# A change to a kernel

A Trainium2 kernel in raw Bass. Each change is traced through the code before it is run; then its result is given, and at the end why.

## The inputs

From the reference program:

~~~python
D_MODEL = 1024
BATCH = 1
SEQ = 256
DEPTH = 2
HEAD_DIM = 64
A_HEADS = 8
A_KV = 2
B_HEADS = 8
B_KV = 2
C_HEADS = 16
D_FF = 2816
GRID_W = 64
Q_BLOCK = 128
WINDOW = 128
NA_KH = 8
NA_KW = 16
ROPE_THETA = 10000.0
EPS = 1e-6
EVEN_IN = (A_HEADS + 2 * A_KV + B_HEADS + 2 * B_KV) * HEAD_DIM
EVEN_OUT = (A_HEADS + B_HEADS) * HEAD_DIM
ODD_IN = 3 * C_HEADS * HEAD_DIM
ODD_OUT = C_HEADS * HEAD_DIM
NEG_INF = -1e30
DEPTH_2 = 1
N_ATTN_HEADS = 8
ATTN_HEAD_DIM = 64
ATTN_WIDTH = N_ATTN_HEADS * ATTN_HEAD_DIM
N_REC_HEADS = 4
REC_HEAD_DIM = 128
REC_WIDTH = N_REC_HEADS * REC_HEAD_DIM
D_MIX = ATTN_WIDTH + REC_WIDTH
IN_COLS = 3 * ATTN_WIDTH + N_ATTN_HEADS + 4 * REC_WIDTH
CONV_WIDTH = 3
FOX_BLOCK = 128
HGRN_CHUNK = 64
LN_EPS = 1e-5
RMS_EPS = 1e-6
DEEPNORM_ALPHA = (2.0 * DEPTH_2) ** 0.25
DEEPNORM_BETA = (8.0 * DEPTH_2) ** -0.25
_drawn_inputs = setup_inputs
def setup_inputs(seed=0):
    out = dict(first_inputs(seed))
    for name, value in second_inputs(seed + 1).items():
        if name != "x":
            out[name + "_2"] = value
    return out
def setup_inputs(seed=0):
    import zlib
    import numpy as np
    out = dict(_drawn_inputs(seed))
    spreads = {}
    factors = {'a_q_norm': 6.509,
     'a_k_norm': 7.196,
     'b_sink': 8.0,
     'c_rel_bias': 3.087,
     'fox_f_bias_2': 4.666,
     'fox_norm_g_2': 3.433,
     'hgrn_norm_g_2': 6.089,
     'ln_mix_b_2': 2.846,
     'conv_b_2': 8.0,
     'ln_ffn_b_2': 2.737}
    for name, (base, spread) in spreads.items():
        noise = np.random.default_rng([zlib.crc32(name.encode()), seed]).standard_normal(out[name].shape)
        drawn = base * np.exp(spread * noise) if base else spread * noise
        out[name] = __import__('jax').numpy.asarray(drawn.astype(out[name].dtype))
    for name, factor in factors.items():
        out[name] = (out[name] * factor).astype(out[name].dtype)
    return out
~~~

## The kernel

This version passes the check below. Parts that the changes do not touch are left out, as marked.

~~~python
from contextlib import ExitStack
import numpy as np
import concourse.bass as bass
from concourse import mybir
F32 = mybir.dt.float32
F32R = mybir.dt.float32r
I32 = mybir.dt.int32
U32 = mybir.dt.uint32
ACT = mybir.ActivationFunctionType
ALU = mybir.AluOpType
AX_X = mybir.AxisListType.X
P = 128
S = 256
TB = S // P
DM = 1024
KC = DM // P
FF = 2816
UNIT = 2048
RING = 3
# ... lines 20 to 25 left out
HD = 64
SCALE = HD ** -0.5
GRID_W = 64
NA_KW = 16
# ... lines 30 to 34 left out
C_IDENT = 0
# ... lines 36 to 42 left out
def constant_table():
# ... lines 44 to 66 left out
    first = np.clip(c - NA_KW // 2, 0, GRID_W - NA_KW)
# ... lines 68 to 76 left out
        for part in range(2):
# ... lines 78 to 82 left out
def build(nc, io, out):
    ctx = ExitStack()
    with ctx:
# ... lines 86 to 91 left out
        def sem(name):
            return ctx.enter_context(nc.semaphore(name))
        raw = [sb(f"raw{n}", [P, UNIT]) for n in range(RING)]
        w_hi = [sb(f"w_hi{n}", [P, UNIT], F32R) for n in range(RING)]
        w_lo = [sb(f"w_lo{n}", [P, UNIT], F32R) for n in range(RING)]
        X = sb("x_tok", [P, TB, DM])
# ... lines 98 to 129 left out
        PS = ctx.enter_context(nc.psum_tensor("ps", [P, 8, 512], F32))
        ident = consts[:, C_IDENT:C_IDENT + P]
# ... lines 132 to 203 left out
        w_landed = [sem(f"w_landed{n}") for n in range(RING)]
        w_hi_ready = sem("w_hi_ready")
        w_lo_ready = sem("w_lo_ready")
# ... lines 207 to 222 left out
        def split_hi(act, n, i=0):
# ... lines 224 to 226 left out
            act.wait_ge(w_landed[slot], 16 * i + 16 * loads(n))
            if n >= RING:
                act.wait_ge(w_released, 3 * i + (n - RING + 1))
            act.activation(w_hi[slot][:, :], raw[slot][:, :], ACT.Copy).then_inc(w_hi_ready, 1)
        def split_lo(dve, n, i=0):
            if isinstance(i, int) and n + 3 * i >= TOTAL_UNITS:
                return
            slot = n % RING
            dve.wait_ge(w_hi_ready, 3 * i + (n + 1))
            dve.tensor_tensor(w_lo[slot][:, :], raw[slot][:, :], w_hi[slot][:, :].bitcast(F32),
                              ALU.subtract).then_inc(w_lo_ready, 1)
# ... lines 238 to 261 stand in the diff
                sp.wait_ge(w_lo_ready, 3 * i + (n - RING + 1))
            sp.dma_start(view(raw[slot]), src).then_inc(w_landed[slot], 16)
        def feat_view(w):
            return w[:, :].rearrange("p (k n) -> p k n", k=KC)
# ... lines 266 to 273 left out
        def load_ranges(sp, n, w, half, cols):
            slot = n % RING
            sp.wait_ge(w_lo_ready, n - RING + 1)
            for a, col in enumerate(cols):
                sp.dma_start(tok_view(raw[slot])[:, :, 256 * a:256 * a + 256],
                             w[half * 512:(half + 1) * 512, col:col + 256].rearrange("(k p) n -> p k n", p=P))\
                  .then_inc(w_landed[slot], 16)
        def down_src(w, row):
            return w[bass.ds(row, 256), :].rearrange("(k p) n -> p k n", p=P)
        def three(mm, o, ahi, alo, bhi, blo, first, last):
            mm(o, ahi, bhi, start=first, stop=False)
# ... lines 285 to 287 left out
        def feat_unit(pe, n, bank, i=0, ready=None, between=None, parts=(0, 1)):
            slot = n % RING
            if 0 in parts:
                pe.wait_ge(w_lo_ready, 3 * i + (n + 1))
            for t in parts:
                if between is not None and t == 1:
                    between(pe)
                for k in range(KC):
                    if ready is not None and t == 0:
                        ready(pe, k)
                    a, b = feat_view(w_hi[slot]), feat_view(w_lo[slot])
# ... lines 299 to 303 left out
        def feat_unit_first(pe, n, bank, norm):
# ... lines 305 to 307 left out
            else:
                pe.wait_ge(w_lo_ready, n + 1)
            a, b = feat_view(w_hi[slot]), feat_view(w_lo[slot])
            for half in range(2):
                if n == 0 and half == 1:
                    pe.wait_ge(w_lo_ready, 1)
# ... lines 314 to 337 left out
        def wide_unit(pe, n, bank, i=0, between=None):
            slot = n % RING
            pe.wait_ge(w_hi_ready, 3 * i + (n + 1))
# ... lines 341 to 344 left out
            pe.wait_ge(w_lo_ready, 3 * i + (n + 1))
# ... lines 346 to 348 left out
        def wide_unit_first(pe, n, norm):
            slot = n % RING
            pe.wait_ge(w_lo_ready, n + 1)
# ... lines 352 to 362 left out
        def wide_unit_start(pe, norm):
            for half in range(2):
                ks = range(4 * half, 4 * half + 4)
                pe.wait_ge((start_hi, w_hi_ready)[half], 1)
# ... lines 367 to 370 left out
                pe.wait_ge((start_lo, w_lo_ready)[half], 1)
# ... lines 372 to 374 left out
        def wide_unit_halves(pe, n, norm):
            slot = n % RING
            pe.wait_ge(w_lo_ready, n + 1)
# ... lines 378 to 396 left out
        def feat_unit_halves(pe, n, bank, norm):
            slot = n % RING
            pe.wait_ge(w_lo_ready, n + 1)
# ... lines 400 to 421 left out
        def weight_fill(pe, n, count):
            slot = n % RING
            pe.wait_ge(w_lo_ready, n + 1)
            for _ in range(count):
                pe.matmul(PS[:, 3, :], w_hi[slot][:, 0:P], w_hi[slot][:, 0:512], start=True, stop=True)
        def tok_unit(pe, n, half, banks, ready=None, done=None, between=None, parts=(0, 1), src=None, off=0,
# ... lines 428 to 430 left out
            if 0 in parts:
                pe.wait_ge(w_lo_ready, n + 1)
# ... lines 433 to 447 left out
        def tok_quarters(pe, n, banks, ready, src, pos, phase, order, done):
            slot = n % RING
            hi, lo = src
            if 0 in pos:
                pe.wait_ge(w_lo_ready, n + 1)
# ... lines 453 to 464 left out
        def down_unit(pe, n, first, last_unit, i=0, between=None):
            hi, lo = (gu_last_hi, gu_last_lo) if last_unit else (gu_hi, gu_lo)
            slot = n % RING
            pe.wait_ge(w_lo_ready, 3 * i + (n + 1))
# ... lines 469 to 502 left out
        class LateNorm:
# ... lines 504 to 514 left out
            def x_wait(self, eng, q):
                if self.at:
                    eng.wait_ge(self.x_ready, 4 * self.at - 4 + q + 1)
                else:
                    eng.wait_ge(x_in[QUARTERS[q][1]], 16)
# ... lines 520 to 523 left out
            def pe_turn(self, pe, q):
                tb, half = QUARTERS[q]
                self.x_wait(pe, q)
                if self.banks[q] in self.banks[:q]:
                    pe.wait_ge(self.lo, 16 * self.at + 4 * self.banks.index(self.banks[q]) + 4)
                for k in range(4):
                    kk = 4 * half + k
                    m = pe.transpose(self.sums(q, k), X[:, tb, kk * P:(kk + 1) * P], ident)
                m.then_inc(self.turned, 1)
            def ready(self, pe, k):
                pe.wait_ge(self.lo, 16 * self.at + (5 + k if k < 4 else 9 + k))
            def act_square(self, act, q):
                tb, half = QUARTERS[q]
                self.x_wait(act, q)
                f = slice(half * 512, (half + 1) * 512)
                act.activation(XN[:, tb, f], X[:, tb, f], ACT.Square, scale=1.0 / 32.0,
                               accum_out=ss[:, 2 * half + tb:2 * half + tb + 1]).then_inc(self.square, 1)
            def act_hi(self, act, q):
                tb, half = QUARTERS[q]
                act.wait_ge(self.turned, 4 * self.at + q + 1)
                for k in range(4):
                    kk = 4 * half + k
                    m = act.activation(h_hi[:, kk, tb * P:(tb + 1) * P], self.sums(q, k), ACT.Copy,
                                       scale=self.gain_col(kk))
                m.then_inc(self.hi, 1)
# ... lines 549 to 554 left out
            def dve_lo(self, dve, q):
                tb, half = QUARTERS[q]
                dve.wait_ge(self.hi, 4 * self.at + q + 1)
                for k in range(4):
                    kk = 4 * half + k
                    at = slice(tb * P, (tb + 1) * P)
                    dve.scalar_tensor_tensor(h_lo[:, kk, at], self.sums(q, k), self.gain_col(kk),
                                             h_hi[:, kk, at].bitcast(F32), ALU.mult, ALU.subtract).then_inc(self.lo, 1)
# ... lines 563 to 577 left out
            def pe_wide(self, pe):
                self.wait_rs(pe)
                for tb in range(TB):
                    m = pe.transpose(PS[:, self.wide_bank, tb * P:(tb + 1) * P], rs_tok[:, tb:tb + 1].to_broadcast([P, P]), ident)
                m.then_inc(self.wide_turned, 1)
            def act_wide(self, act):
                act.wait_ge(self.wide_turned, self.wides)
                act.activation(rs_wide[:, :], PS[:, self.wide_bank, 0:S], ACT.Copy).then_inc(self.wide_ready, 1)
# ... lines 586 to 589 left out
        class Norm:
# ... lines 591 to 598 left out
            def pe_turn(self, pe, q):
                tb, half = QUARTERS[q]
                pe.wait_ge(self.normed, self.at * 4 + q + 1)
                for k in range(4):
                    kk = 4 * half + k
                    m = pe.transpose(PS[:, self.banks[q], k * P:(k + 1) * P], self.src[:, tb, kk * P:(kk + 1) * P], ident)
                m.then_inc(self.turned, 1)
# ... lines 606 to 634 left out
        class Ffn:
# ... lines 636 to 645 left out
            def __init__(self, at, name, wg, wu, wd, norm, after, conv=False):
                self.u0, self.b = first_unit[name], at * FF_STEPS
                self.wg, self.wu, self.wd, self.norm, self.conv = wg, wu, wd, norm, conv
                self.after, self.banks_before = after, 3 * at
                if conv:
# ... lines 651 to 654 left out
            def sp(self, sp):
                u = self.u0
                if u:
                    load_unit(sp, u, feat_src(self.wg, 0), feat_view)
                load_unit(sp, u + 1, feat_src(self.wu, 0), feat_view)
                load_unit(sp, u + 2, feat_src(self.wg, 256), feat_view)
                load_unit(sp, u + 3, feat_src(self.wu, 256), feat_view)
                load_unit(sp, u + 4, down_src(self.wd, 0), down_view)
                with sp.Fori(0, FF_STEPS - 2) as i:
                    load_unit(sp, u + 5, feat_src(self.wg, i * 256 + 512), feat_view, i)
                    load_unit(sp, u + 6, feat_src(self.wu, i * 256 + 512), feat_view, i)
                    load_unit(sp, u + 7, down_src(self.wd, i * 256 + 256), down_view, i)
                load_unit(sp, u + 3 * FF_STEPS - 1, down_src(self.wd, FF - 256), down_view)
            def pe(self, pe, following=None):
                u = self.u0
                if self.conv:
                    wide_unit_halves(pe, u, self.norm)
                    self.up(pe, u + 1, 1, 0, None)
                else:
                    if u == 0:
# ... lines 675 to 681 stand in the diff
                down_unit(pe, u + 4, True, False)
                with pe.Fori(0, FF_STEPS - 2) as i:
                    self.up(pe, u + 5, 0, i, i + 2)
                    self.up(pe, u + 6, 1, i, i + 2)
# ... lines 686 to 688 left out
                def turns(pe, q):
                    if q:
                        following.pe_turn(pe, q - 1)
                down_unit(pe, u + 3 * FF_STEPS - 1, False, True, between=None if following is None else turns)
                if following is not None:
                    following.pe_turn(pe, 2)
            def up(self, pe, n, which, i, free, between=None):
                if free is not None:
                    pe.wait_ge(self.gate_added if which == 0 else self.up_added, free + self.b)
                wide_unit(pe, n, 2 * which, i, between=between)
            def act_second_halves(self, act, which, at):
                act.wait_ge(w_released, self.u0 + 1 + which + at)
                o = (conv_u[:, which] if self.conv else (ffn_act, ffn_up)[which]).rearrange("p (t s) -> p t s", t=2)
                act.activation(o, PS[:, 2 * which:2 * which + 2, S:2 * S], ACT.Copy)                   .then_inc((self.gate_second, self.up_second)[which], 1)
            def add_halves(self, dve, which, i):
                dve.wait_ge((self.gate_second, self.up_second)[which], i + (self.b + 1))
                o = (conv_u[:, which] if self.conv else (ffn_act, ffn_up)[which]).rearrange("p (t s) -> p t s", t=2)
                dve.tensor_tensor(o, PS[:, 2 * which:2 * which + 2, 0:S], o, ALU.add)                   .then_inc((self.gate_added, self.up_added)[which], 1)
# ... lines 707 to 729 left out
                m.then_inc(self.a_conv if which == 0 else self.u_conv, 1)
            def act_step(self, act, i, first):
                u, r = self.u0, (0 if first else i - 1)
# ... lines 733 to 745 stand in the diff
                self.act_second_halves(act, 1, at_u)
                if self.conv:
                    self.conv_tap2(act, 1, i)
# ... lines 749 to 755 left out
                if not first and split_first:
                    split_hi(act, u + 6, i=r)
                act.wait_ge(self.gu_done, i + (self.b + 1))
                if not first and not last:
                    act.wait_ge(w_released, u + 3 * r + 5)
                hi = gu_last_hi if last else gu_hi[:, :, :]
                act.activation(hi, ffn_gu.rearrange("p (t s) -> p t s", t=2), ACT.Copy)\
# ... lines 763 to 765 left out
            def act(self, act):
                self.act_step(act, 0, True)
                self.act_step(act, 1, False)
                with act.Fori(1, FF_STEPS - 2) as i:
                    self.act_step(act, i + 1, False)
                self.act_step(act, FF_STEPS - 1, False)
# ... lines 772 to 779 stand in the diff
                    if first:
                        self.norm.wait_wide(dve)
                    dve.wait_ge(self.gate_added, i + (self.b + 1))
                    gate = ffn_act.rearrange("p (t s) -> p t s", t=2)
                    self.norm.scale(dve, gate, gate).then_inc(self.gate_scaled, 1)
                split_lo(dve, u + 3 if first else u + 5, i=r)
                self.add_halves(dve, 1, i)
                if self.conv:
# ... lines 788 to 790 left out
                    if not first:
                        dve.wait_ge(self.gulo_done, i + self.b)
                    dve.tensor_tensor(ffn_gu, ffn_act, ffn_up, ALU.mult).then_inc(self.gu_done, 1)
                else:
                    dve.wait_ge(self.up_added, i + (self.b + 1))
                    dve.wait_ge(self.act_done, i + (self.b + 1))
                    if not first:
# ... lines 798 to 801 left out
                if not first and split_first:
                    split_lo(dve, u + 6, i=r)
                dve.wait_ge(self.guhi_done, i + (self.b + 1))
                hi, lo = (gu_last_hi, gu_last_lo) if last else (gu_hi[:, :, :], gu_lo[:, :, :])
                dve.tensor_tensor(lo, ffn_gu.rearrange("p (t s) -> p t s", t=2), hi.bitcast(F32), ALU.subtract)\
                   .then_inc(self.gulo_done, 1)
                if not split_first:
                    split_lo(dve, u + 6, i=r)
            def dve(self, dve, then=None, following=None):
                self.dve_step(dve, 0, True)
                if not self.conv:
# ... lines 813 to 816 left out
                if not self.conv:
# ... lines 818 to 834 left out
        class OutProj:
# ... lines 836 to 839 left out
            def sp(self, sp):
                for j in range(4):
                    rows = j // 2 if self.passes is None else self.passes[j // 2][0]
# ... lines 843 to 885 left out
        class Proj:
# ... lines 887 to 926 left out
            def pe(self, pe, n, parts=(0, 1)):
# ... lines 928 to 940 left out
                elif isinstance(chunk, Proj.Feat):
                    feat_unit(pe, self.u0 + n, chunk.bank, ready=ready, parts=parts,
                              between=self.norm.pe_wide if self.feat_first and n == 1 else None)
                else:
                    tok_unit(pe, self.u0 + n, j, (chunk.bank, chunk.bank + 1), ready=ready, parts=parts,
                             between=turn if self.late and n == 0 else second_bank if j == 0 and second_free else None)
# ... lines 947 to 950 left out
            def act(self, act, n, split=True):
# ... lines 952 to 959 left out
                if self.late and isinstance(chunk, Proj.Feat):
                    act.wait_ge(self.dve_out, c + 1)
                    act.activation(chunk.out, chunk.scaled, ACT.Copy).then_inc(self.act_out, 1)
# ... lines 963 to 969 left out
                elif chunk.lo is not None:
                    act.activation(chunk.out, src, ACT.Copy).then_inc(self.act_out, 1)
                else:
                    act.activation(chunk.out[:, 0, :], src[:, 0, :], ACT.Copy).then_inc(self.act_out, 1)
            def dve(self, dve, n, split=True):
# ... lines 975 to 996 left out
                if chunk.lo is not None:
                    dve.tensor_tensor(chunk.lo, src, chunk.out.bitcast(F32), ALU.subtract).then_inc(self.dve_out, 1)
# ... lines 999 to 1006 left out
        class Attention:
# ... lines 1008 to 1080 left out
            def pe_turn(self, pe, g):
                pe.wait_ge(self.scaled, g + 1)
                self.pe_blocks(pe, g)
# ... lines 1084 to 1171 left out
            def act_turned(self, act, g):
# ... lines 1173 to 1176 left out
                act.activation(hi[:, 0:n], bank[:, 0:n], ACT.Copy).then_inc(self.pt_hi_ready, 1)
# ... lines 1178 to 1184 left out
            def halves(self, pair):
                for a in range(2):
                    rows = slice(a * HD, (a + 1) * HD)
# ... lines 1188 to 1196 left out
            def act_out(self, act, pair):
                act.wait_ge(self.out_ready, 2 * pair + 2)
                if self.outs is not None:
                    hi, _, src = self.outs(pair)
                    act.activation(hi, src, ACT.Copy).then_inc(self.hi, 1)
# ... lines 1202 to 1217 left out
            def dve_out(self, dve, pair):
                dve.wait_ge(self.hi, pair + 1)
                if self.outs is not None:
                    hi, lo, src = self.outs(pair)
                    dve.tensor_tensor(lo, src, hi.bitcast(F32), ALU.subtract).then_inc(self.lo, 1)
# ... lines 1223 to 1286 left out
        class EvenTurn:
# ... lines 1288 to 1310 left out
            def act_banded_q(self, act):
                self.unit_done(act, 1)
                self.proj.norm.wait_rs(act)
                act.activation(even_q_raw[:, 1, :], PS[:, 7, :], ACT.Copy, scale=rs_tok[:, 1:2]).then_inc(self.banded_q_in, 1)
# ... lines 1315 to 1319 left out
            def act_v(self, act):
                act.wait_ge(self.kv_in, TB)
                for twin in range(2):
                    act.activation(even_v_hi[:, :, :, twin], even_v_src, ACT.Copy).then_inc(self.v_hi, 1)
# ... lines 1324 to 1380 left out
            def pool_v(self, pool):
                for twin in range(2):
                    pool.wait_ge(self.v_hi, twin + 1)
                    pool.tensor_tensor(even_v_lo[:, :, :, twin], even_v_src, even_v_hi[:, :, :, twin].bitcast(F32),
                                       ALU.subtract).then_inc(self.v_lo, 1)
# ... lines 1386 to 1443 left out
            def pe_turn(self, pe, n):
                if n == 0:
                    pe.wait_ge(self.banded_q, 1)
                    pe.wait_ge(self.rotated, 1)
                elif n == 1:
                    pe.wait_ge(self.banded_k, 1)
                else:
                    pe.wait_ge(self.axial, TB)
                    pe.wait_ge(self.att.max_ready, 8)
                    pe.wait_ge(self.att.pt_lo_ready, 8)
                for slot in ((0, 1, 2, 3), (4,), (0, 1, 2, 3, 4))[n]:
                    bank = self.BANKS[slot // 2]
                    for tb in range(TB):
                        m = pe.transpose(PS[:, bank, (slot % 2) * S + tb * P:(slot % 2) * S + (tb + 1) * P],
                                         R[:, tb, slot * P:(slot + 1) * P], ident)
                    if slot % 2 or slot == 4:
                        m.then_inc(self.turned, 1)
# ... lines 1461 to 1467 left out
            def act_turn(self, act, n):
                for at, br, j in self.groups(n):
                    hi, _, src = self.place(br, j)
                    act.wait_ge(self.turned, at + 1)
                    act.activation(hi, src, ACT.Copy).then_inc(self.act_read, 1)
            def dve_turn(self, dve, n):
                for at, br, j in self.groups(n):
                    hi, lo, src = self.place(br, j)
                    dve.wait_ge(self.act_read, at + 1)
                    dve.tensor_tensor(lo, src, hi.bitcast(F32), ALU.subtract).then_inc(self.dve_read, 1)
# ... lines 1478 to 1490 left out
        def stats_of(dve, ready):
            def stats(q, tb, half):
                dve.wait_ge(ready, q + 1)
                dve.bn_stats(bn[:, tb, half, :], X[:, tb, half * 512:(half + 1) * 512]).then_inc(stats_done, 1)
            return stats
        def layer_norm(dve, at, g, b, rows_in, done, norm=None):
# ... lines 1497 to 1546 left out
        class FoxGates:
# ... lines 1548 to 1562 left out
            def pool_load(self, pool):
                pool.wait_ge(bias_masked, 1)
                pool.dma_start(wf, io["w_in_2"][0, :, FA:FA + 8].rearrange("(k p) n -> p k n", p=P)).then_inc(self.wf_in, 16)
# ... lines 1566 to 1570 left out
            def act_wf(self, act):
                act.wait_ge(self.wf_in, 16)
                act.wait_ge(self.wf_zero, 1)
                act.activation(self.groups(wf_hi), self.source(), ACT.Copy).then_inc(self.wf_hi, 1)
            def pool_wf(self, pool):
                pool.wait_ge(self.wf_hi, 1)
                pool.tensor_tensor(self.groups(wf_lo), self.source(), self.groups(wf_hi).bitcast(F32),
                                   ALU.subtract).then_inc(self.wf_lo, 1)
# ... lines 1579 to 1601 left out
            def pe_bias(self, pe, j, o):
                for tb, at in enumerate((0, S)):
                    n = (tb + 1) * P
                    for a in range(2):
                        rows = slice(64 * a, 64 * a + 40)
                        pe.matmul(o[a][:, at:at + n], fox_query[rows, tb * P:(tb + 1) * P], fox_key[rows, j, 0:n],
                                  start=tb == 0, stop=False, skip_group_check=True)
        class Recurrence:
# ... lines 1610 to 1628 left out
            def pool(self, pool):
                pool.memset(hg_st[:, :, :], 0.0).then_inc(self.st_zero, 1)
                pool.wait_ge(self.b_ready, 1)
                for n, m in enumerate((64,) + LEVELS):
# ... lines 1633 to 1643 left out
                    pool.tensor_tensor(d.rearrange("p (c w) -> p c w", w=w), b.rearrange("p (c w) -> p c w", w=w),
                                       ref.to_broadcast([P, 1024 // w, w]), ALU.subtract).then_inc(self.d_ready, 1)
# ... lines 1646 to 1663 left out
            def dve_gates(self, dve):
# ... lines 1665 to 1668 left out
                dve.tensor_tensor(hg_k, hg_k, hg_d, ALU.subtract).then_inc(self.k_arg, 1)
# ... lines 1670 to 1843 left out
        n_ffn1_0 = LateNorm(0, first_unit["ffn1_0"] + 1, 0, wides=1, **after_out)
# ... lines 1845 to 1869 left out
        def even_outs(pair):
            rows = slice((pair % 2) * HD, (pair % 2 + 1) * HD)
# ... lines 1872 to 1878 left out
        def odd_slot(g, slot, tokens):
            rows = slice((g % 2) * HD, (g % 2 + 1) * HD)
            return QK_hi[rows, slot, tokens], odd_lo(slice(slot, slot + 1))[rows, 0, tokens]
        def fox_part(g, slot, lo, tokens):
            rows = slice((g % 2) * HD, (g % 2 + 1) * HD)
# ... lines 1884 to 1896 left out
        att_fox = Attention("att_fox", 8,
                            lambda g, tb: fox_part(g, 0, fox_q_lo, slice(tb * P, (tb + 1) * P)),
                            lambda g: fox_part(g, 4, fox_k_lo, slice(0, S)),
# ... lines 1900 to 1902 left out
        even_in = Proj("even_in", io["even_w_in"][0], n_mix_0,
                       [Tok(768, 6, 0, None), Tok(512, 4, 0, None, ranges=(512, 1280)), Tok(0, 6, 0, None)])
        even_turn = EvenTurn(even_in, att_even)
        def odd_qk(first, j, bank, free):
            at = slice(first + 2 * j, first + 2 * j + 2)
            return Feat((first // 8) * DM + j * 256, bank, free, QK_hi[:, at, :], odd_lo(at), odd_scaled(at))
        def odd_v(c, bank, free):
            f = slice(c * 512, (c + 1) * 512)
            return Tok(2 * DM + c * 512, bank, free, V_hi[:, :, f], odd_v_lo[:, :, f])
        odd_in = Proj("odd_in", io["odd_w_qkv"][0], n_mix_1,
                      [odd_qk(0, 0, 6, 0), odd_qk(8, 0, 7, 0), odd_qk(0, 1, 6, 1), odd_qk(8, 1, 7, 2), odd_v(0, 4, 0),
                       odd_qk(0, 2, 6, 3), odd_qk(8, 2, 7, 4), odd_v(1, 6, (6, 7)), odd_qk(0, 3, 6, 8), odd_qk(8, 3, 7, 8)])
        def rec_feat(col, j, bank, free, slot, lo=None):
            at = slice(slot + 2 * j, slot + 2 * j + 2)
# ... lines 1917 to 1919 left out
        rec_in = Proj("rec_in", io["w_in_2"][0], n_emb,
# ... lines 1921 to 1928 left out
        ffn1_0 = Ffn(0, "ffn1_0", io["ffn1_w_gate"][0], io["ffn1_w_up"][0], io["ffn1_w_down"][0], n_ffn1_0, n_mix_0.x_ready)
        even_out = OutProj("even_out", io["even_w_out"][0], att_even.ready, n_ffn2_0.x_ready, 0, ((6, 7), (5, 1)),
                           passes=((1, (banded_hi, banded_lo)), (0, (h_hi, h_lo))))
        ffn2_0 = Ffn(1, "ffn2_0", io["ffn2_w_gate"][0], io["ffn2_w_up"][0], io["ffn2_w_down"][0], n_ffn2_0, n_ffn1_1.x_ready)
        ffn1_1 = Ffn(2, "ffn1_1", io["ffn1_w_gate"][1], io["ffn1_w_up"][1], io["ffn1_w_down"][1], n_ffn1_1, n_mix_1.x_ready)
        odd_out = OutProj("odd_out", io["odd_w_out"][0], att_odd.ready, n_ffn2_1.x_ready, 1, ((6, 7), (0, 1)),
                          src=(QK_hi[:, 0:KC, :], T_r))
        ffn2_1 = Ffn(3, "ffn2_1", io["ffn2_w_gate"][1], io["ffn2_w_up"][1], io["ffn2_w_down"][1], n_ffn2_1, final_x)
# ... lines 1937 to 1945 stand in the diff
        EVEN_TENSOR = steps("unit-0 unit-1 unit-2 rows-0 unit-3 rope_turn-0 first-4 rope_turn-1 second-4 scores-0 first-5 "
                            "scores-1 second-5 scores-2 turn-0 values-0 turn-1 scores-3 values-1 turn-2 values-2 turn-3 "
                            "rope_turn-2 values-3 scores-4 out_first-0 scores-5 turn-4 out_second-0 scores-6 values-4 turn-5 "
                            "scores-7 out_first-1 turn-6 values-5 out_second-1 values-6 turn-7 values-7 out_early-2 "
# ... lines 1950 to 1959 left out
        ODD_TENSOR = steps("unit-0 unit-1 unit-2 scores-0 unit-3 unit-4 turn-0 scores-1 unit-5 unit-6 values-0 scores-2 "
                           "turn-1 unit-7 values-1 scores-3 turn-2 unit-8 scores-4 values-2 turn-3 unit-9 scores-5 values-3 "
                           "turn-4 unit-10 unit-11 values-4 turn-5 scores-6 first-0 scores-7 values-5 turn-6 out-0 values-6 "
# ... lines 1963 to 1968 left out
        ODD_VECTOR = steps("split_lo-2 unit-0 unit-1 split_lo-3 max-0 unit-2 split_lo-4 split_lo-5 exp-0 unit-3 split_lo-6 "
                           "max-1 unit-5 exp-1 lo-0 split_lo-7 max-2 lo-1 split_lo-8 unit-6 exp-2 split_lo-9 unit-7 out_lo-0 "
                           "max-3 lo-2 exp-3 max-4 split_lo-10 exp-4 lo-3 out_lo-1 unit-9 out_lo-2 split_lo-11 lo-4 max-5 "
                           "unit-10 split_lo-12 out_lo-3 exp-5 unit-11 split_lo-13 lo-5 max-6 exp-6 out_lo-4 max-7 out_lo-5 "
# ... lines 1973 to 1976 left out
        REC = steps("split_hi-2 split_lo-2 unit-0 fox_gates-0 split_hi-3 fox_z-0 gates_first-0 split_lo-3 unit-1 "
                    "gates-0 split_hi-4 split_lo-4 unit-2 k-0 split_hi-5 chunk_exps-0 fox_chain-0 unit-3 silu_q-0 "
                    "chunks-0 split_lo-5 unit-4 diag-0 mm64-0 read64-0 diag_read-0 split_hi-6 split_lo-6 first-5 "
                    "mm128-0 read128-0 level-0 split_hi-7 split_lo-7 fox_decay-0 second-5 level_mm-0 level-1 "
                    "level_read-0 first-6 scores-0 max-0 exp-0 second-6 level_mm-1 level-2 level_read-1 split_hi-8 "
                    "split_lo-8 first-7 second-7 turn-0 hi-0 lo-0 level_mm-2 level-3 level_read-2 split_hi-9 "
                    "split_lo-9 first-8 values-0 scores-1 max-1 exp-1 second-8 level_mm-3 level-4 level_read-3 turn-1 "
                    "hi-1 lo-1 split_hi-10 split_lo-10 first-9 values-1 second-9 level_mm-4 level-5 level_read-4 "
                    "split_hi-11 split_lo-11 scores-2 max-2 exp-2 first-10 level_mm-5 level_read-5 turn-2 hi-2 lo-2 "
                    "second-10 scores-3 max-3 exp-3 split_hi-12 split_lo-12 unit-11 values-2 turn-3 split_hi-13 "
                    "split_lo-13 hi-3 lo-3 split_hi-14 split_lo-14 silu_gate-0 first-12 values-3 fox_out-0 second-12 "
                    "unit-13 split_hi-15 gated-0 split_lo-15 rec_mm-0 rec_sums-0 rec_out-0 rec_proj-0 proj_first-1 "
                    "gated-1 rec_proj-1 rec_proj-2 rec_proj-3")
        REC_NEEDS = {("scores", 0): 6, ("values", 0): 7, ("scores", 2): 9}
        x_in = [sem(f"x_in{tb}") for tb in range(TB)]
# ... lines 1992 to 2007 left out
        conv_rows = pt_sb[0:44, 0, :, :].rearrange("p a b -> p (a b)").rearrange("p (a n) -> p a n", a=4)
        block = ctx.enter_context(nc.Block())
        @block.sync
# ... lines 2011 to 2020 stand in the diff
            ffn2_0.sp(sp)
            ffn1_1.sp(sp)
            odd_in.sp(sp)
# ... lines 2024 to 2028 left out
            for q, (tb, half) in enumerate(QUARTERS):
                sp.wait_ge(out_x, q + 1)
                f = slice(half * 512, (half + 1) * 512)
                sp.dma_start(out[0, tb * P:(tb + 1) * P, f], X[:, tb, f]).then_inc(out_stored, 16)
            sp.wait_ge(out_stored, 16 * 4)
        @block.gpsimd
        def _(pool):
            def load_rel(part):
                for b in range(2):
                    src = bass.AP(tensor=io["c_rel_bias"].tensor, offset=8 * part * REL_H * REL_W + (5 - b) * REL_W - 48,
# ... lines 2039 to 2045 stand in the diff
            pool.dma_start(conv_rows[:, 3, :], io["conv_b_2"][0].rearrange("(k n) -> k n", n=P)).then_inc(rows_in, 16)
            pool.dma_start(sink[:, :], io["b_sink"][0].partition_broadcast(P)).then_inc(sink_in, 16)
            pool.memset(no_mask, 0.0).then_inc(even_turn.zeroed, 1)
            pool.memset(fbias[:, :], 0.0).then_inc(fox.zeroed, 1)
            pool.wait_ge(fox.zeroed, 1)
            for g in range(4):
                pool.dma_start(fbias[32 * g:32 * g + 8, :], io["fox_f_bias_2"][0].rearrange("(h a) -> h a", a=1))\
                    .then_inc(fox.bias_in, 16)
            pool.dma_start(qk_gain[:, 0], io["a_q_norm"][0].partition_broadcast(P)).then_inc(even_turn.const, 16)
            pool.dma_start(qk_gain[:, 1], io["a_k_norm"][0].partition_broadcast(P)).then_inc(even_turn.const, 16)
# ... lines 2056 to 2070 left out
            pool.dma_start(mix_gain[:, 0:512], io["fox_norm_g_2"][0].partition_broadcast(P)).then_inc(gain_in, 16)
            pool.dma_start(mix_gain[:, 512:1024], io["hgrn_norm_g_2"][0].partition_broadcast(P)).then_inc(gain_in, 16)
# ... lines 2073 to 2094 left out
            pool.dma_start(rowvec[:, 0, :], io["final_norm"].partition_broadcast(P)).then_inc(vec_in, 16)
            pool.dma_start(rowvec[:, 1, :], io["ln_emb_g_2"].partition_broadcast(P)).then_inc(vec_in, 16)
            pool.dma_start(V[:, 0, :], io["ln_emb_b_2"].partition_broadcast(P)).then_inc(vec_in, 16)
# ... lines 2098 to 2101 left out
            pool.dma_start(rowvec[:, 1, :], io["ln_mix_b_2"][0].partition_broadcast(P)).then_inc(vec2_in, 16)
            rec_out.pool(pool)
            pool.wait_ge(att_fox.out_ready, 8)
            pool.dma_start(rowvec[:, 0, :], io["ln_mix_g_2"][0].partition_broadcast(P)).then_inc(vec2_in, 16)
            pool.wait_ge(n_conv.normed, 3 * 4)
            pool.dma_start(rowvec[:, 0, :], io["ln_ffn_g_2"][0].partition_broadcast(P)).then_inc(vec3_in, 16)
            pool.dma_start(rowvec[:, 1, :], io["ln_ffn_b_2"][0].partition_broadcast(P)).then_inc(vec3_in, 16)
            pool.wait_ge(vec3_in, 32)
        @block.scalar
        def _(act):
            for n, name in enumerate(("ffn1_norm", "mix_norm", "ffn2_norm")):
                act.dma_start(g_rows[16 * n:16 * (n + 1), :], io[name].rearrange("l (k p) -> (l k) p", p=P))\
# ... lines 2114 to 2128 stand in the diff
            act.wait_ge(sink_in, 16)
            for what, n in EVEN_SCALAR:
                if what == "split_hi":
                    split_hi(act, even_in.u0 + n)
# ... lines 2133 to 2191 left out
                    n_gated.act(act, half=n)
                elif what == "rec_proj":
                    rec_proj.act(act, n)
            n_conv.act(act)
# ... lines 2196 to 2208 stand in the diff
            n_mix_0.dve(dve)
            dve.wait_ge(sink_in, 16)
            dlink(dve, dve.tensor_scalar(neg_sink[:, :], sink[:, :], -1.0, None, ALU.mult))
            dve.wait_ge(even_turn.zeroed, 1)
            for what, n in EVEN_VECTOR:
                if what == "split_lo":
                    split_lo(dve, even_in.u0 + n)
                elif what == "rows":
# ... lines 2217 to 2241 left out
            for what, n in ODD_VECTOR:
                if what == "unit":
                    odd_in.dve(dve, n, split=False)
                elif what == "split_lo":
                    split_lo(dve, odd_in.u0 + n)
# ... lines 2247 to 2255 left out
            for what, n in REC:
                if what in ("unit", "second"):
                    rec_in.dve(dve, n, split=False)
                elif what == "split_lo":
                    split_lo(dve, rec_in.u0 + n)
# ... lines 2261 to 2288 left out
                elif what == "rec_proj":
                    rec_proj.dve(dve, n, stats_of(dve, mixed_x))
            layer_norm(dve, 1, rowvec[:, 0, :], rowvec[:, 1, :], vec2_in, n_conv.normed, n_conv)
            conv_ffn.dve(dve, stats_of(dve, conv_x))
# ... lines 2293 to 2306 stand in the diff
                    even_turn.pe_unit_ready(pe, n)
                    even_in.pe(pe, n, parts=(0, 1) if what == "unit" else (0,))
                elif what == "second":
                    even_in.pe(pe, n, parts=(1,))
                elif what == "rows":
# ... lines 2312 to 2316 left out
                elif what == "rope_turn":
                    even_turn.pe_turn(pe, n)
# ... lines 2319 to 2341 left out
            for what, n in ODD_TENSOR:
                if what == "unit":
                    odd_in.pe(pe, n)
                elif what == "first":
# ... lines 2346 to 2405 left out
def kernel(**inputs):
# ... lines 2407 to 2411 left out
    arrays, io = {}, {}
    for name in _INS + ["consts"]:
# ... lines 2414 to 2420 left out
        io[name] = nc.dram_tensor(f"in_{name}_dram", a.shape, _mybir.dt.from_np(a.dtype), kind="ExternalInput").ap()
# ... lines 2422 to 2425 left out
~~~

## The check

Each version is built for the chip and then run in the instruction-level simulator with its race detector on. The run must end, and the outputs must be finite and agree with the reference within bounds. A version can fail by a data race, a semaphore race, a deadlock, NaN or inf, wrong values, a read of memory that it has not written, or a refusal by the build. The simulator fills memory that was never written with NaN and refuses most reads of bytes that still belong to an earlier tile.

## Change 1, to the kernel above

~~~diff
--- before.py
+++ after.py
@@ -238,24 +238,27 @@
         start_in = sem("start_in")
         start_hi = sem("start_hi")
         start_lo = sem("start_lo")
-        def split_hi_start(act, part):
-            f = slice(part * UNIT // 2, (part + 1) * UNIT // 2)
-            act.wait_ge(start_in, 16)
-            act.activation(w_hi[0][:, f], raw[0][:, f], ACT.Copy).then_inc(start_hi, 1)
-        def split_hi_start_pool(pool, part):
-            f = slice(part * UNIT // 2, (part + 1) * UNIT // 2)
-            pool.wait_ge(w_landed[0], 16)
-            pool.tensor_copy(w_hi[0][:, f], raw[0][:, f]).then_inc(w_hi_ready, 1)
-        def split_lo_start(dve, part):
-            f = slice(part * UNIT // 2, (part + 1) * UNIT // 2)
-            dve.wait_ge((start_hi, w_hi_ready)[part], 1)
+        START = [slice(part * UNIT // 2, (part + 1) * UNIT // 2) for part in range(2)]
+        def split_start_pool(pool):
+            f = START[0]
+            pool.wait_ge(start_in, 16)
+            pool.tensor_copy(w_hi[0][:, f], raw[0][:, f]).then_inc(start_hi, 1)
+            pool.wait_ge(start_hi, 1)
+            pool.tensor_tensor(w_lo[0][:, f], raw[0][:, f], w_hi[0][:, f].bitcast(F32),
+                               ALU.subtract).then_inc(start_lo, 1)
+        def split_hi_start(act):
+            f = START[1]
+            act.wait_ge(w_landed[0], 16)
+            act.activation(w_hi[0][:, f], raw[0][:, f], ACT.Copy).then_inc(w_hi_ready, 1)
+        def split_lo_start(dve):
+            f = START[1]
+            dve.wait_ge(w_hi_ready, 1)
             dve.tensor_tensor(w_lo[0][:, f], raw[0][:, f], w_hi[0][:, f].bitcast(F32),
-                              ALU.subtract).then_inc((start_lo, w_lo_ready)[part], 1)
-        def load_start(sp, w):
-            for part in range(2):
-                rows = slice(part * DM // 2, (part + 1) * DM // 2)
-                sp.dma_start(feat_view(raw[0])[:, 4 * part:4 * part + 4, :],
-                             w[rows, 0:256].rearrange("(k p) n -> p k n", p=P)).then_inc((start_in, w_landed[0])[part], 16)
+                              ALU.subtract).then_inc(w_lo_ready, 1)
+        def load_start(sp, w, part):
+            rows = slice(part * DM // 2, (part + 1) * DM // 2)
+            sp.dma_start(feat_view(raw[0])[:, 4 * part:4 * part + 4, :],
+                         w[rows, 0:256].rearrange("(k p) n -> p k n", p=P)).then_inc((start_in, w_landed[0])[part], 16)
         def load_unit(sp, n, src, view, i=0):
             slot = n % RING
             if n >= RING:
@@ -675,7 +678,9 @@
                         wide_unit_start(pe, self.norm)
                     else:
                         wide_unit_first(pe, u, self.norm)
-                    self.up(pe, u + 1, 1, 0, None, between=self.norm.pe_wide)
+                    self.up(pe, u + 1, 1, 0, None, between=self.norm.pe_wide if u else None)
+                    if u == 0:
+                        self.norm.pe_wide(pe)
                 self.up(pe, u + 2, 0, 0, 1)
                 self.up(pe, u + 3, 1, 0, 1)
                 pe.wait_ge(self.gulo_done, self.b + 1)
@@ -733,13 +738,15 @@
                 if first:
                     at_g, at_u = 0, 0
                     split_hi(act, u + 2)
-                    if not self.conv:
+                    if not self.conv and u:
                         self.norm.act_wide(act)
                 else:
                     at_g = 3 * r + 2
                     at_u = 3 * r + 2
                     split_hi(act, u + 4, i=r)
                 self.act_second_halves(act, 0, at_g)
+                if first and u == 0:
+                    self.norm.act_wide(act)
                 if self.conv:
                     self.conv_tap2(act, 0, i)
                 split_hi(act, u + 3 if first else u + 5, i=r)
@@ -772,8 +779,12 @@
                 split_hi(act, self.u0 + 3 * FF_STEPS + 1)
             def dve_step(self, dve, i, first):
                 u, r = self.u0, (0 if first else i - 1)
-                split_lo(dve, u + 2 if first else u + 4, i=r)
-                self.add_halves(dve, 0, i)
+                if first and u == 0:
+                    self.add_halves(dve, 0, i)
+                    split_lo(dve, u + 2)
+                else:
+                    split_lo(dve, u + 2 if first else u + 4, i=r)
+                    self.add_halves(dve, 0, i)
                 if self.conv:
                     self.conv_taps(dve, 0, i)
                 else:
@@ -1937,9 +1948,10 @@
         rec_proj = OutProj("rec_out", io["w_o_2"][0], n_gated.ready, mixed_x, 2, ((4, 5), (6, 7)), alpha=ALPHA)
         w_up = io["w_up_2"][0]
         conv_ffn = Ffn(4, "conv_ffn", w_up[:, 0:FF], w_up[:, FF:2 * FF], io["w_down_2"][0], n_conv, conv_x, conv=True)
+        fill_zero = sem("fill_zero")
         def start_fill(pe, count):
             for n in range(count):
-                pe.transpose(PS[:, 7, 0:P], ident, ident)
+                pe.matmul(PS[:, 7, :], w_hi[1][:, 0:P], w_hi[1][:, 0:512], start=True, stop=True)
         def steps(text):
             return [(what, int(n)) for what, n in (x.split("-") for x in text.split())]
         AXIAL_BY_POOL = False
@@ -2011,10 +2023,10 @@
         def _(sp):
             for half in range(2):
                 f = slice(half * 512, (half + 1) * 512)
-                if half == 1:
+                sp.dma_start(X[:, :, f], io["x"][0, :, f].rearrange("(t p) n -> p t n", p=P)).then_inc(x_in[half], 16)
+                if half == 0:
                     sp.dma_start(ident, io["consts"][:, 0:P]).then_inc(ident_in, 16)
-                sp.dma_start(X[:, :, f], io["x"][0, :, f].rearrange("(t p) n -> p t n", p=P)).then_inc(x_in[half], 16)
-            load_start(sp, io["ffn1_w_gate"][0])
+                load_start(sp, io["ffn1_w_gate"][0], half)
             ffn1_0.sp(sp)
             even_in.sp(sp)
             even_out.sp(sp)
@@ -2039,7 +2051,7 @@
                                   ap=[[1, GRID_W], [REL_H * REL_W, 8], [1, REL_N]])
                     pool.dma_start(rel_rows[b * GRID_W:(b + 1) * GRID_W, :].rearrange("p (h n) -> p h n", h=8), src)\
                         .then_inc(bias_in, 16)
-            split_hi_start_pool(pool, 1)
+            split_start_pool(pool)
             pool.wait_ge(w_lo_ready, 4)
             pool.dma_start(consts[:, P:], io["consts"][:, P:C_N]).then_inc(consts_in, 16)
             pool.dma_start(conv_rows[:, 0:3, :], io["conv_w_2"][0].rearrange("a (k n) -> k a n", n=P)).then_inc(rows_in, 16)
@@ -2114,15 +2126,15 @@
                     .then_inc(g_rows_in, 16)
             act.wait_ge(ident_in, 16)
             act.activation(mv[:, :, 0], ident[:, 0:2], ACT.Copy)
+            for q in range(2):
+                n_ffn1_0.act_square(act, q)
             act.wait_ge(g_ready, 1)
-            for part in range(2):
-                n_ffn1_0.act_hi(act, 2 * part)
-                n_ffn1_0.act_hi(act, 2 * part + 1)
-                if part == 0:
-                    split_hi_start(act, part)
+            for q in range(4):
+                n_ffn1_0.act_hi(act, q)
+            split_hi_start(act)
             act.wait_ge(w_hi_ready, 1)
             split_hi(act, 1)
-            for q in range(4):
+            for q in range(2, 4):
                 n_ffn1_0.act_square(act, q)
             ffn1_0.act(act)
             n_mix_0.act(act)
@@ -2196,13 +2208,13 @@
             conv_ffn.act(act)
         @block.vector
         def _(dve):
+            dve.memset(w_hi[1][:, 0:512].bitcast(F32), 0.0).then_inc(fill_zero, 1)
             dve.wait_ge(g_turned, 1)
             dve.tensor_copy(gcol[:, :], PS[:, 6, 0:6 * KC]).then_inc(g_ready, 1)
             dve.wait_ge(g_ready, 1)
-            for part in range(2):
-                n_ffn1_0.dve_lo(dve, 2 * part)
-                n_ffn1_0.dve_lo(dve, 2 * part + 1)
-                split_lo_start(dve, part)
+            for q in range(4):
+                n_ffn1_0.dve_lo(dve, q)
+            split_lo_start(dve)
             split_lo(dve, 1)
             n_ffn1_0.dve_rs(dve)
             ffn1_0.dve(dve, following=n_mix_0)
@@ -2293,14 +2305,16 @@
             layer_norm(dve, 2, rowvec[:, 0, :], rowvec[:, 1, :], vec3_in, out_x)
         @block.tensor
         def _(pe):
+            pe.wait_ge(fill_zero, 1)
+            start_fill(pe, 6)
             pe.wait_ge(ident_in, 16)
-            for q in range(2):
-                n_ffn1_0.pe_turn(pe, q)
+            n_ffn1_0.pe_turn(pe, 0)
             pe.wait_ge(g_rows_in, 16 * 3)
             pe.transpose(PS[:, 6, 0:6 * KC], g_rows, consts[0:6 * KC, C_IDENT:C_IDENT + 6 * KC]).then_inc(g_turned, 1)
+            n_ffn1_0.pe_turn(pe, 1)
+            start_fill(pe, 4)
             for q in range(2, 4):
                 n_ffn1_0.pe_turn(pe, q)
-            start_fill(pe, 8)
             ffn1_0.pe(pe, following=n_mix_0)
             for what, n in EVEN_TENSOR:
                 if what in ("unit", "first"):
~~~

### Trace

1. The hunks, in order.
   - Start helpers: Pool takes both splits of half 0 of unit 0 (`raw[0]`, `w_hi[0]`, `w_lo[0]`, columns 0:1024; `start_in`, `start_hi`, `start_lo`). ACT and DVE take half 1 (`w_landed[0]`, `w_hi_ready`, `w_lo_ready`). `load_start` takes a part.
   - `Ffn.pe`: for u == 0, `pe_wide` moves after unit 1.
   - `act_step`: for u == 0, `act_wide` moves after the gate halves.
   - `dve_step`: first trip of u == 0, `add_halves` precedes `split_lo(2)`.
   - `start_fill`: matmuls on `w_hi[1]` into PSUM bank 7, new semaphore `fill_zero`.
   - sync: x half 0, ident, weight part 0, x half 1, weight part 1.
   - gpsimd: calls `split_start_pool`.
   - scalar: squares 0 and 1 first, then four `act_hi`, then `split_hi_start`, `split_hi(1)`, squares 2 and 3.
   - vector: memset of `w_hi[1]`, four `dve_lo`, `split_lo_start`.
   - tensor: 6 fills, turn 0, gain transpose, turn 1, 4 fills, turns 2 and 3.

2. Do the new Pool instructions have legal operands? All are in SBUF. The copy from F32 to an F32R tile on Pool stood in the removed `split_hi_start_pool`, and a Pool subtract with a bitcast F32R operand stands in `pool_v`. Between the two, `pool.wait_ge(start_hi, 1)` orders the read of `w_hi[0]` after its write, as the Trainium skill's GPSIMD page asks where a later Pool instruction depends on an earlier one. No PSUM operand appears, so these are sound.

3. Are the bytes of half 0 there? `load_start(sp, w, 0)` fills `feat_view(raw[0])[:, 0:4, :]`, which is columns 0 to 1023, and signals `start_in` 16. Pool waits for 16. Half 1 goes to `w_landed[0]` 16, which ACT waits for. Each DMA has a semaphore of its own at this point, and the next increment of `w_landed[0]` comes from unit 3. Closed by `pool.wait_ge(start_in, 16)` and `act.wait_ge(w_landed[0], 16)`.

4. Does PE see both halves of unit 0? `wide_unit_start` waits on `(start_hi, w_hi_ready)[half]` and `(start_lo, w_lo_ready)[half]`. Half 0: Pool raises `start_hi` and `start_lo` to 1. Half 1: ACT raises `w_hi_ready` to 1, DVE raises `w_lo_ready` to 1. `split_hi(act, 1)` follows `act.wait_ge(w_hi_ready, 1)`, and `split_lo(dve, 1)` waits for `w_hi_ready` 2, so the counts keep their order.

5. Who reuses half 0's buffers? `w_hi[0]` is rewritten by `split_hi(3)` after `act.wait_ge(w_released, 1)`; that release is PE's finish of unit 0, which waited on `start_lo`. `w_lo[0]` is rewritten by `split_lo(3)` after `w_hi_ready` 4, which follows the same release. Both close.

6. `raw[0]` is the third buffer. `load_unit(sp, 3, ...)` has slot 3 % 3 = 0 and waits only `sp.wait_ge(w_lo_ready, 3 * i + (n - RING + 1))`, i.e. 1, and then writes all of `raw[0]` by DMA. What does `w_lo_ready` = 1 prove? In the old code DVE did both `split_lo_start` parts in order, part 0 after ACT's `start_hi` and part 1 after Pool's `w_hi_ready`, so the value 1 covered every reader of `raw[0]`. Now the increment is on DVE's subtract of columns 1024:2048 alone. Pool's copy and subtract read columns 0:1024 and signal only `start_hi` and `start_lo`.

7. Is there another chain from Pool to that increment?
   - DVE before it: `g_turned`, `g_ready`, four `dve_lo` waiting on `hi`, then `w_hi_ready` 1.
   - ACT before it: `ident_in`, x arrivals through `x_wait`, `g_ready`, `turned` 1 to 4, `w_landed[0]`.
   - PE before turn 4: `fill_zero`, `ident_in`, x arrivals, `g_rows_in`, and perhaps `lo` for a repeated bank.
   - None of these is raised by a Pool instruction. PE meets `start_hi` and `start_lo` only in `wide_unit_start`, after all four turns.
   - SP waits for nothing from PE: units 1 and 2 have n < RING, and unit 3 waits for `w_lo_ready` only.
   So the DMA of unit 3 and Pool's two reads of `raw[0][:, 0:1024]` are unordered. On usual timing Pool may finish first, since part 0 arrives before x half 1, but that is chance, not order: the engines run independently and Pool has `load_rel` DMAs to issue first.

8. Does the remaining fill code hold? The memset covers `w_hi[1][:, 0:512]`; PE waits `fill_zero` 1 and reads 0:128 and 0:512, so nothing unwritten is read. ACT overwrites `w_hi[1]` in `split_hi(1)` after `act_hi` of q = 3 waited for `turned` 4; turn 3 follows all ten fills on PE, and the Trainium skill's TensorE page has matmuls start and complete in program order. That reuse is ordered. Each fill is 128 x 512 fp32, one bank, with start and stop set.

9. Could bank 7 hold turned x? `after_out`, which gives the norm's banks, is left out. The old fills wrote bank 7 straight after turns 2 and 3 without a wait for readers, so a turned bank there would have been overwritten in code that passed. Likewise bank 6 took the gain transpose after turns 0 and 1 and before 2 and 3, with no wait on `gcol`'s copy; it is distinct from the turned banks.

10. Can the reordered wide steps deadlock? PE finishes units 0 and 1 (`w_lo_ready` 2 from DVE's `split_lo(1)`), then waits for rs. DVE's `dve_rs` needs the squares; ACT issues 2 and 3 before `ffn1_0.act`. ACT: `split_hi(2)`, then `act_second_halves` at `w_released` 1, then `act_wide`. DVE: `add_halves` gets `gate_second` 1, `split_lo(2)` gets `w_hi_ready` 3, then `wait_wide`. PE's unit 2 waits `gate_added` 1, which is already given. Every wait is fed; no cycle appears.

11. Weighing: values, initial writes, operands and counts hold on the printed lines. The one fault is the reuse of `raw[0]` in step 7, where the semaphore that frees the slot no longer stands for Pool's reads. The bytes would probably be right on the simulated timing, so wrong values rank below it; a detector that follows semaphore order should report Pool's read against the SP load of unit 3. The forecast is a data race.

Verdict before the run: it fails with a data race (chance of passing: 15 in 100).

### Result

The version failed with a data race.

~~~text
RaceCondition: Single-core race (core 0)
WRITE(raw0) without proper synchronization with prior op READ(raw0) which is Pool instruction #7, but this WRITE is only synchronized with Pool instructions through #4. The current op is SDMA packets on HWDGE queue of SP (qSPDynamicHW) engines 0,1,2,3,4,5,6,7,8,9,10,11,12,13,14,15 (#7 on engine 0).
Prior Instruction I-398 :  PL TensorTensor wait:S[start_hi]>=1 out=[dt.float32r@w_lo0_set:[[2048, 128], [1, 1024]]] in=[dt.float32@raw0_set:[[2048, 128], [1, 1024]], dt.float32@w_hi0_set:[[2048, 128], [1, 1024]]] op=AluOpType.subtract  update:S[start_lo]++1
Current Instruction I-68 :  SP DMACopy wait:S[w_lo_ready]>=1 out=[dt.float32@raw0_set:[[2048, 128], [256, 8], [1, 256]]] in=[dt.float32@in_ffn1_w_up_dram_set+256:[[2816, 128], [360448, 8], [1, 256]]] queue=qSPDynamicHW mode=Copy oob_is_err=True cce_op=AluOpType.bypass single_packet=False ant_dge_precooked=True  update:S[w_landed0]+=16
~~~

## Trying a fix

Steps 6 and 7 found this fault. Pool #7 is the subtract that reads `raw0` columns 0:1024 and raises `start_lo`; the write is unit 3's load under `w_lo_ready` >= 1, which DVE raises without any wait on Pool. A wait in `split_lo_start` restores that count's meaning for every waiter.

~~~diff
--- before.py
+++ after.py
@@ -253,4 +253,5 @@
         def split_lo_start(dve):
             f = START[1]
+            dve.wait_ge(start_lo, 1)
             dve.wait_ge(w_hi_ready, 1)
             dve.tensor_tensor(w_lo[0][:, f], raw[0][:, f], w_hi[0][:, f].bitcast(F32),
~~~

The chain becomes Pool subtract, `start_lo`, DVE subtract, `w_lo_ready` 1, SP load. Pool's copy lies before its subtract through `start_hi`, so both reads are covered. No count changes. The printed Pool split waits only for `start_in`, which needs nothing from DVE, so no cycle arises. The remaining risk is a second fault hidden behind this early one, likely in the moved wide steps or bank 7, whose surrounding lines are partly left out. Chance of passing: 88 in 100.

The patched version passed the check.

The run confirms that the added wait orders both Pool reads before the load of unit 3, in the simulator; the patched version was not run on a chip. It cures the fault. The forecast's "waits only for `start_in`" is false: the Pool split also waits for `start_hi`, which its own copy raises. Given up is the freedom of DVE's half 1 subtract from Pool's half 0 work; a wait on `start_lo` in SP before unit 3's load would keep it, untested.

## Why change 1 failed

The deciding rule comes from the overview page of the Trainium skill: engines are independent and synchronize only through semaphores. The waits before one engine, or a DMA it issues, overwrites a buffer must therefore, taken together, follow the last read by each other engine that reads it.

In the passing kernel DVE waited on `start_hi` and then `w_hi_ready` and did both subtracts itself, in order. The value 1 therefore covered every reader.

A chip has the same hole. If Pool lags, unit 3's weights replace half 0 under its reads. How often that would happen was not measured.

The trace in hindsight. The forecast of the trace was right. Steps 6 and 7 decided it. The message names the subtract, the later of the two reads.

Step 7 is loose in "PE before turn 4": the turns run 0 to 3, and the fourth, q = 3, is meant. Step 7 is false in saying that Pool has `load_rel` DMAs to issue first: the printed lines before `split_start_pool(pool)` only define `load_rel` and do not call it. The conclusion is unaffected.

Step 2 states the Pool rule too widely: the page asks for a wait where a later Pool instruction reads partitions that a different Q7 core wrote. Here both instructions cover the same partitions from the same start, so each core reads what it wrote. The wait is still a sound order.

Step 9 rested on the left-out `after_out` and on inference from the earlier fills. The patched version, which differs from the failing one only by the wait, passed. That settles in the simulator the doubts on bank 7, on operands, and on the cycle that step 10 looked for.

To carry over. When part of a buffer's reading moves to another engine, check that the waits before the buffer's next overwrite, here a DMA load, still follow that engine's last read, and not only the reads of the engine that raises the old count. The order may come through that count or through a second semaphore.
